# A change to a kernel

A Trainium2 kernel in raw Bass. Each change is traced through the code before it is run; then its result is given, and at the end why.

## The inputs

From the reference program:

~~~python
D_MODEL = 1024
BATCH = 1
SEQ = 512
DEPTH = 1
HEAD_DIM = 128
HEADS_PER_GROUP = 4
DILATION_GROUPS = ((128, 1), (512, 4), (2048, 16))
N_GROUPS = 3
ATT_WIDTH = HEADS_PER_GROUP * HEAD_DIM
QKV_WIDTH = N_GROUPS * ATT_WIDTH
BAND_BLOCK = 128
LRU_WIDTH = D_MODEL
LRU_BLOCKS = 16
LRU_BLOCK_DIM = LRU_WIDTH // LRU_BLOCKS
CONV_WIDTH = 4
LRU_C = 8.0
N_BRANCHES = 2
NORM_EPS = 1e-6
NEG_INF = -1e30
SPLIT_SIZES = (QKV_WIDTH, QKV_WIDTH, QKV_WIDTH, ATT_WIDTH, LRU_WIDTH, LRU_WIDTH, N_BRANCHES * D_MODEL)
IN_WIDTH = 3 * QKV_WIDTH + ATT_WIDTH + 2 * LRU_WIDTH + N_BRANCHES * D_MODEL
DEPTH_2 = 2
GRID_W = 64
CTX_LEN = 256
D_MIX = D_MODEL
N_MIXERS = 4
GROUP_W = D_MIX // N_MIXERS
N_PARTS = 10
D_IN = N_PARTS * GROUP_W
CONV_A_K = 31
DIFF_HEADS = 4
DIFF_DQK = GROUP_W // (2 * DIFF_HEADS)
DIFF_DV = 2 * DIFF_DQK
ROPE_HALF = DIFF_DQK // 2
ROPE_BASE = 10000.0
Q_BLOCK = 128
CHUNK = 128
SG_GROUPS = 4
SG_DIM = GROUP_W // SG_GROUPS
CONV_D_K = 3
D_FF = 4 * D_MODEL
def setup_inputs(seed=0):
    out = dict(first_inputs(seed))
    for name, value in second_inputs(seed + 1).items():
        if name != "x":
            out[name + "_2"] = value
    return out
def setup_inputs(seed=0):
    import zlib
    import numpy as np
    out = dict(_drawn_inputs(seed))
    spreads = {}
    factors = {'b_mod': 3.873,
     'g_pre': 3.011,
     'conv_b': 6.335,
     'b_rg': 60.387,
     'b_ig': 48.782,
     'g_post': 3.747,
     'conv_a_b_2': 8.0,
     'ln_a_g_2': 7.551,
     'ln_a_b_2': 64.0,
     'lam_q1_2': 4.619,
     'lam_k1_2': 6.512,
     'lam_q2_2': 8.0,
     'lam_k2_2': 8.0,
     'subln_g_2': 7.421,
     'sg_ln_g_2': 8.0,
     'sg_ln_b_2': 64.0,
     'sg_b_2': 7.877,
     'norm2_g_2': 4.059}
    for name, (base, spread) in spreads.items():
        noise = np.random.default_rng([zlib.crc32(name.encode()), seed]).standard_normal(out[name].shape)
        drawn = base * np.exp(spread * noise) if base else spread * noise
        out[name] = __import__('jax').numpy.asarray(drawn.astype(out[name].dtype))
    for name, factor in factors.items():
        out[name] = (out[name] * factor).astype(out[name].dtype)
    return out
~~~

## The kernel

This version passes the check below. Parts that the changes do not touch are left out, as marked.

~~~python
import math
from contextlib import ExitStack
import numpy as np
import concourse.bass as bass
from concourse import mybir
F32 = mybir.dt.float32
F32R = mybir.dt.float32r
ACT = mybir.ActivationFunctionType
ALU = mybir.AluOpType
AX_X = mybir.AxisListType.X
P = 128
D = 1024
KT = D // P
T = 512
# ... lines 15 to 19 left out
CW = 256
WF = KT * CW
L2 = 2
GW = 256
TAPS_A = 31
FF = 4096
NFB = FF // D
XPA = TX + 60
XPD = TX + 4
CONV_STEPS = 2 * TAPS_A
# ... lines 30 to 36 stand in the diff
C_MRG = C_GL + N_GL
C_PB = C_MRG + N_MRG
C_ATT = C_PB + N_PB
C_PA = C_ATT + 2 * N_ATT
C_WO = C_PA + N_PA
C_L = C_WO + N_WO
N_WIN, N_WOUT, N_FF = 10, 4, 8 * NFB
HANDED = (C_GL + 1, C_MRG + N_MRG + 1, C_ATT + 1)
N_L = N_WIN + N_WOUT + N_FF
N_CHUNKS = C_L + L2 * N_L
M1, M2 = 3 * KT, 6 * KT
# ... lines 48 to 67 stand in the diff
            take(C_L + N_WIN + N_WOUT + 8 * b + m_, 2 if m_ < 4 else 1)
    assert t == N_MV
    return slots
MV_SLOTS = mv_slots()
# ... lines 72 to 77 left out
VOFF, NV = {}, 0
for _n, _k in VECS:
    VOFF[_n] = (NV, _k)
    NV += _k
class Plan:
    def __init__(self, l):
        self.per = 5 if l == 0 else 4
        self.units = 4 * self.per
        self.cut = 3 * self.per
        self.u0 = 20 * l
        self.a, self.b = (6, 68) if l == 0 else (6, 65)
        self.v_t = 1
        self.mean, self.sums, self.spread, self.turn, self.mix = (53, 56, 57, 60, 62) if l == 0 else (44, 49, 52, 56, 59)
# ... lines 91 to 101 left out
class Map:
    def __init__(self, nc, base):
        self.nc, self.base = nc, ceil32(base)
    def at(self, name, shape, kb, dt=F32):
        n = 4
        for s in shape[1:]:
            n *= s
        assert self.base + int(kb * 1024) + n <= self.nc.sbuf_usable_end, name
        return self.nc.alloc_sbuf_tensor_at(name, list(shape), dt, offset=self.base + int(kb * 1024))
class Chain:
    def __init__(self, eng, sem):
        self.eng, self.sem, self.n = eng, sem, 0
    def link(self, ins):
        ins.then_inc(self.sem, 1)
# ... lines 116 to 130 stand in the diff
            sem(f"{name}_{x}") for x in ("scaled", "high", "shifted", "low"))
def tile(ap, i):
    return ap[:, bass.ds(i, 1), :].rearrange("p o t -> p (o t)")
def build(nc, wst, mst, cbt, vec, xin, cin, gst, cst, msk, rop, row, sgw, sgb, out):
    with ExitStack() as ctx:
# ... lines 136 to 147 stand in the diff
        mvc = m.at("mvc", [P, 2 * M2], 86.0625)
        consts = m.at("consts", [P, 4 * P], 86.5)
        ident, ones, perm = consts[:, 0:P], consts[:, P:2 * P], consts[:, 2 * P:3 * P]
        avg = consts[:, 3 * P:4 * P]
        small = m.at("small", [P, 512], 88.5)
        mask = m.at("mask", [P, 772], 90.5)
        hxh = m.at("hxh", [P, KT, T], 96, F32R)
        hxl = m.at("hxl", [P, KT, T], 112, F32R)
        def vcol(name, j=0, n=None):
            o, k = VOFF[name]
            return vecs[:, o + j:o + (k if n is None else j + n)]
        cols = [0]
        def scol(n):
# ... lines 161 to 168 stand in the diff
        sdx, rsx, sdq, rsq, epsc = scol(4), scol(4), scol(2), scol(2), scol(1)
        nmx, lsum, rsum = scol(2), scol(2), scol(2)
        mod2_0 = cols[0]
# ... lines 172 to 178 left out
        banks = ctx.enter_context(nc.psum_tensor("banks", [P, 8, 512], F32))
        acc = banks[:, 0:4, :].rearrange("p (c b) t -> p c (b t)", c=2)
        aux = banks[:, 4:8, :]
# ... lines 182 to 185 left out
        score = flat[:, 2560:4096]
        y_att = [flat[:, 2048 + 1024 * c:2048 + 1024 * c + TX] for c in range(2)]
# ... lines 188 to 193 stand in the diff
        gates = m.at("gates", [P, 2 * KT, T], 128)
        gate_a = gates[:, 0:KT, :]
        mv_sb = m.at("mv_sb", [P, D], 156)
        mix = gates[:, KT:2 * KT, :]
        uc = m.at("uc", [P, KT, T], 160)
# ... lines 199 to 202 left out
        r_, i_, tau, a_, z_, x_ = (lr[:, k, :] for k in range(6))
        wgate = m.at("wgate", [P, 2, 2 * P], 76)
        qkvg = m.at("qkvg", [P, 2 * N_ATT, T], 160)
        att = m.at("att", [P, 4, T], 76)
        vn = m.at("vn", [P, 12, P], 200)
        s_sb = m.at("s_sb", [P, 2, 768], 48)
        pt = m.at("pt", [P, 2, 768], 54)
        ath = m.at("ath", [P, 4, T], 160, F32R)
        atl = m.at("atl", [P, 4, T], 168, F32R)
        o32 = m.at("o32", [P, KT, T], 176)
        nsq = m.at("nsq", [P, KT, T], 160)
        nt_ = m.at("nt_", [P, 2, T], 192)
# ... lines 215 to 250 left out
        fxl = m.at("fxl", [P, KT, T], 160, F32R)
        fch = m.at("fch", [P, KT, TC], 176, F32R)
# ... lines 253 to 259 stand in the diff
        mv_loaded = [sem(f"mv_loaded{s}") for s in range(MV_RING)]
        mv_used, mv_half = sem("mv_used"), sem("mv_half")
        ld_c1, ld_c2 = sem("ld_c1"), sem("ld_c2")
        acc_ready = [sem(f"acc_ready{c}") for c in range(2)]
        acc_free = [sem(f"acc_free{c}") for c in range(2)]
        silu_c = sem("silu_c")
        mod_cols = sem("mod_cols")
        dve_step = sem("dve_step")
        qk_dram = [nc.dram_tensor(f"qk_parts{l}", (4, 2, P, TX), F32, kind="Internal").ap() for l in range(L2)]
        x_dram = [nc.dram_tensor(f"x_kept{l}", (P, KT, T), F32, kind="Internal").ap() for l in range(L2)]
        qk_kept = [sem(f"qk_kept{b}") for b in range(2)]
        x_kept = sem("x_kept")
        stacked = [sem(f"stacked{b}") for b in range(2)]
        x_back = [sem(f"x_back{b}") for b in range(2)]
        SX = Side(sem, "x_norm", T, aux[:, 3, 0:4], aux[:, 1, 0:T], sdx, rsx, ntx)
        SC = Side(sem, "c_norm", TC, aux[:, 0, 0:2], aux[:, 2, 0:TC], sdq, rsq, ntc)
        eps_set, coefs = sem("eps_set"), sem("coefs")
        ctx_part, x_part, ctx_free, x_free = (sem(x) for x in ("ctx_part", "x_part", "ctx_free", "x_free"))
        u_tap0 = sem("u_tap0")
        g_loaded = [sem(f"g_loaded{s}") for s in range(2)]
# ... lines 280 to 282 left out
        at_vt, at_vn, at_s, at_m, at_nm, at_e, at_p, at_t, at_pt, at_o, at_out = (
            sem(f"at_{x}") for x in ("vt", "vn", "s", "m", "nm", "e", "p", "t", "pt", "o", "out"))
# ... lines 285 to 288 left out
        ld_ctx, ld_vec = sem("ld_ctx"), sem("ld_vec")
# ... lines 290 to 295 left out
        m_mean, m_cen, m_sq, m_st, m_sd, m_rs, m_bc, m_t, m_fin, gelus = (
            sem(f"ln_{x}") for x in ("mean", "cen", "sq", "st", "sd", "rs", "bc", "t", "fin", "gelu"))
# ... lines 298 to 300 left out
        q_s, q_m, q_e, q_w, q_t, q_pt, q_o, q_on = (
            sem(f"diff_{x}") for x in ("s", "m", "e", "w", "t", "pt", "o", "on"))
        o_sq, o_var, o_sd, o_n, o_t = (sem(f"sub_{x}") for x in ("sq", "var", "sd", "n", "t"))
        sg_added = sem("sg_added")
# ... lines 305 to 311 stand in the diff
            n_ff.append(Norm(SX, True))
            c_mix.append(Norm(SC, True))
# ... lines 314 to 317 left out
        def attend(pe, hp):
            base = 8 * hp
            for c in range(2):
                pe.wait_ge(acc_free[c], C_ATT + (hp + 1) * N_ATT)
# ... lines 322 to 369 left out
        def attend_act(act, hp):
            base = 8 * hp
            def exps(u):
                act.wait_ge(at_nm, u + 1)
                act.activation(s_sb[:, u % 2, :], s_sb[:, u % 2, :], ACT.Exp, bias=nmx[:, u % 2:u % 2 + 1],
                               accum_out=lsum[:, u % 2:u % 2 + 1]).then_inc(at_e, 1)
# ... lines 376 to 422 left out
        def layer(pe, l, gemm, norm_sums, norm_spread, wait_low, weights, step):
# ... lines 424 to 426 left out
            nj = 6 if l == 0 else 4
# ... lines 428 to 444 left out
            def scores(v):
                h, j = v // p.per, v % p.per
                st = stack[h % 2]
# ... lines 448 to 671 left out
        def layer_act(act, l, split, norm_square, norm_root, norm_high, mod_shift):
# ... lines 673 to 760 left out
            def scaled(v):
# ... lines 762 to 764 left out
                for e in range(1 if j < 4 else 2):
                    ins = act.activation(onat[:, j + e, 64 * h:64 * h + 64], vals[:, 64 * e:64 * e + 64], ACT.Identity,
                                         scale=drs[:, z + 2 * e:z + 2 * e + 1])
# ... lines 768 to 923 left out
            if l == 0:
# ... lines 925 to 931 stand in the diff
                for k in range(KT):
                    norm_high(SX, n_mix[1], hxh, k, mod_shift(0, k, 0))
# ... lines 934 to 939 left out
        def layer_dve(dve, link, l, split, norm_inverse, norm_scale, modulate, modulation, coefficients):
# ... lines 941 to 943 left out
            nj = wx // P
# ... lines 945 to 958 left out
            def rotate(b):
                src, scale = qk[b], (QSCALE, 1.0)[b]
# ... lines 961 to 975 left out
            def conv(count):
                for _ in range(min(count, CONV_STEPS - taps[0])):
                    tap, c = taps[0] // 2, taps[0] % 2
# ... lines 979 to 982 left out
                    else:
                        dve.wait_ge(conv_step, CONV_STEPS * l + taps[0] - 1)
                        ins = dve.scalar_tensor_tensor(aconv[:, c, 0:wc], gpad[:, c, tap:tap + wc], w,
# ... lines 986 to 988 left out
            for j in range(5):
                n = base + j
                if j == 1:
                    dve.wait_ge(pads, l + 1)
                    for c in range(2):
                        dve.wait_ge(acc_free[c], n + 1)
                        for o, d, w in ((0, 15, T), (T, T + 45, TC))[:2 if two else 1]:
                            ins = dve.tensor_tensor(gpad[:, c, d:d + w], av[:, c, o:o + w], sigt[:, c, o:o + w], ALU.mult)
# ... lines 997 to 1160 left out
            def residual(t, c, part, segs, done):
                for z in segs:
# ... lines 1163 to 1165 left out
                    ins = dve.scalar_tensor_tensor(x_, acc[:, c, o:o + w], small[:, bass.ds(2 * t + g0, 1)], x_,
# ... lines 1167 to 1199 left out
            def ff(b, end=False):
                for i in range(2):
                    for s in range(2):
                        n = 8 * b + (base + 2 * i + s)
                        for c in range(2):
# ... lines 1205 to 1211 left out
                            ins = dve.tensor_tensor(fxl[:, t, :], fsq[:, c, 0:T], fxh[:, t, :].bitcast(F32), ALU.subtract)
                            if two:
                                ins = dve.tensor_tensor(fcl[:, t, :], fsq[:, c, T:TX], fch[:, t, :].bitcast(F32),
# ... lines 1215 to 1218 left out
                for i in range(4):
# ... lines 1220 to 1240 left out
                    if end and two and i == 2:
                        ff_modulation(b, 7)
                        dve.wait_ge(mv_used, N_MV)
            for b in range(NFB):
                ff(b, end=(b == NFB - 1))
        @block.sync
        def _(sync):
# ... lines 1248 to 1263 stand in the diff
                else:
                    sync.wait_ge(x_done, KT)
                sync.dma_start(x_dram[l], xT[:]).then_inc(x_kept, 16)
# ... lines 1267 to 1289 left out
            def bring_back(l, part):
# ... lines 1291 to 1293 left out
                sync.dma_start(xT[:, k, :], x_dram[l][:, k, :]).then_inc(x_back[part], 16)
                if part and l == 0:
                    sync.dma_start(cT[:], cin).then_inc(x_back[1], 16)
            for n in range(N_CHUNKS):
                if n == C_L + N_WIN + N_WOUT:
                    sync.wait_ge(y_lo, KT)
                    sync.dma_start(rows[:], row[1]).then_inc(ld_rows[1], 16)
                    sync.dma_start(rope[:], rop).then_inc(ld_rope[1], 16)
                l, j = divmod(n - C_L, N_L)
                if l >= 0 and j == 0:
# ... lines 1304 to 1310 stand in the diff
                if l >= 0 and j == 3:
                    keep_qk(l, 1)
# ... lines 1313 to 1317 left out
            for k in range(KT):
                sync.wait_ge(x_done, KT + k + 1)
                sync.dma_start(out[:, k, :], xT[:, k, :]).then_inc(stored, 16)
            sync.wait_ge(stored, 16 * KT)
        @block.gpsimd
        def _(pool):
# ... lines 1324 to 1330 stand in the diff
                    pool.wait_ge(SC.shifted, KT * q.m + k + 1)
                    pool.tensor_tensor(hcl[:, k, :], ntc[:, k % 3, :], hch[:, k, :].bitcast(F32), ALU.subtract
                                       ).then_inc(SC.low, 1)
# ... lines 1334 to 1340 stand in the diff
            pool.wait_ge(atl_done, 4)
            pool.dma_start(cT[:], cin).then_inc(ld_ctx, 16)
            add_square(SX, n_post, nsq, 1)
# ... lines 1344 to 1367 left out
        def _(pe):
            def gemm(n, s, rhs, first=False, ready=None, between={}, order=tuple(range(KT)), at=None):
                weights(n)
                steps = [(k, c) for k in order for c in range(2)] if ready else \
                    [(k, c) for c in range(2) for k in order]
                for k, c in steps:
# ... lines 1374 to 1387 stand in the diff
                pe.wait_ge(d.squared, KT * (q.i + 1))
                for j in range(d.nj):
                    last = pe.matmul(d.st[:, j:j + 1], sq[:, slot, j * P:(j + 1) * P], ones[:, 0:1], start=False,
                                     stop=True, skip_group_check=True)
                last.then_inc(d.summed, 1)
# ... lines 1393 to 1396 left out
                                     start=True, stop=True)
                last.then_inc(d.spread, 1)
# ... lines 1399 to 1409 stand in the diff
                        last = pe.matmul(o, w[:, k, c, :], r[part][:, k, :],
                                         start=(k == order[0] and w is wh and part == 0),
# ... lines 1412 to 1422 stand in the diff
                    pe.wait_ge(lru_ri, 2 * j)
                for g in range(2):
                    last = pe.matmul(aux[:, 1 + g, :], wgate[:, j % 2, g * P:(g + 1) * P], tile(uc, j),
# ... lines 1426 to 1428 left out
            for j in range(N_PB):
                gemm(C_PB + j, j % 2, [(bh, bl, 0, T)], at=own_bank,
                     ready=None if j else lambda k: pe.wait_ge(lru_lo, k + 1))
            for hp in range(2):
# ... lines 1433 to 1445 stand in the diff
                    if c < 2:
                        pe.wait_ge(acc_free[c], n)
# ... lines 1448 to 1454 left out
                    last.then_inc(pa_ready if c < 2 else acc_ready[c % 2], 1)
# ... lines 1456 to 1477 left out
            for l in range(L2):
                layer(pe, l, gemm, norm_sums, norm_spread, wait_low, weights, step)
            norm_sums(SX, n_fin, nsqf)
            norm_spread(SX, n_fin)
# ... lines 1482 to 1500 stand in the diff
                act.wait_ge(d.summed, q.i + 1)
                act.activation(d.sd, d.st, ACT.Sqrt, bias=epsc, scale=1.0 / D).then_inc(d.rooted, 1)
            def norm_high(d, q, hi, k, shift):
                act.wait_ge(d.scaled, KT * q.m + k + 1)
                act.activation(hi[:, k, :], d.nt[:, k % 3, :], ACT.Identity, bias=shift).then_inc(d.high, 1)
                if d is SC:
                    act.wait_ge(d.high, KT * q.m + k + 1)
                    act.activation(d.nt[:, k % 3, :], d.nt[:, k % 3, :], ACT.Identity, bias=shift).then_inc(d.shifted, 1)
# ... lines 1509 to 1542 stand in the diff
                    for c in range(2):
                        act.wait_ge(acc_ready[c], 2 * i + s + C_GL + 1)
                        act.activation(tile(sg, 4 * i + 2 * s + c), own_bank(s, c), ACT.Silu
# ... lines 1546 to 1548 left out
            def merged(j):
                for c in range(2):
                    act.wait_ge(acc_ready[c], C_MRG + j + 1)
                    if j == N_MRG - 1:
                        act.wait_ge(mv_used, MV_SLOTS[C_MRG - 1][-1] + 1)
# ... lines 1554 to 1628 left out
            for l in range(L2):
                layer_act(act, l, split, norm_square, norm_root, norm_high, mod_shift)
        @block.vector
        def _(dve):
# ... lines 1633 to 1648 stand in the diff
                        if t > M1:
                            dve.wait_ge(mv_half, t - M1)
                        dve.scalar_tensor_tensor(out, w, 1.0, c2[:, 0], ALU.mult, ALU.mult,
                                                 accum_out=mvc[:, col:col + 1]).then_inc(mv_half, 1)
                        dve.scalar_tensor_tensor(w, w, 1.0, c2[:, 1], ALU.mult, ALU.mult,
                                                 accum_out=mvc[:, col + 1:col + 2]).then_inc(mv_used, 1)
            def norm_inverse(d, q):
                dve.wait_ge(d.rooted, q.i + 1)
                dve.reciprocal(d.rs, d.sd).then_inc(d.inverted, 1)
            def norm_scale(d, q, src, k, scale):
                if k == 0:
                    dve.wait_ge(d.spread, q.i + 1)
                if k >= 3:
                    dve.wait_ge(d.low, KT * q.m + k - 2)
                dve.scalar_tensor_tensor(d.nt[:, k % 3, :], src[:, k, :], scale, d.bc, ALU.mult, ALU.mult
                                         ).then_inc(d.scaled, 1)
            def norm_low(d, q, hi, lo, k, shift):
                dve.wait_ge(d.high, KT * q.m + k + 1)
                dve.scalar_tensor_tensor(lo[:, k, :], d.nt[:, k % 3, :], shift, hi[:, k, :].bitcast(F32),
                                         ALU.add, ALU.subtract).then_inc(d.low, 1)
# ... lines 1669 to 1679 left out
            def coefficients(l):
                link(dve.tensor_tensor(mod2, mvc[:], vcol(f"ada_b{l}"), ALU.add))
                for i, g in enumerate(("n1g", "n2g")):
                    o = 2 * KT * (3 * i + 1)
# ... lines 1684 to 1696 stand in the diff
            link(dve.tensor_tensor(l_z, l_z, l_e, ALU.mult))
            link(dve.tensor_tensor(l_z2, l_z, l_z, ALU.mult))
            link(dve.tensor_scalar(l_q, l_z2, 1.0 / 19, None, ALU.mult))
            for d in range(17, 1, -2):
                link(dve.scalar_tensor_tensor(l_q, l_q, 1.0 / d, l_z2, ALU.add, ALU.mult))
            link(dve.scalar_tensor_tensor(l_q, l_q, 1.0, l_z, ALU.add, ALU.mult))
# ... lines 1703 to 1744 stand in the diff
                dve.wait_ge(lru_ta, 2 * j + 2)
                link(dve.tensor_tensor(z_, a_, a_, ALU.mult))
                dve.scalar_tensor_tensor(z_, z_, 1.0, tau, ALU.add, ALU.mult).then_inc(lru_z, 1)
# ... lines 1748 to 1753 left out
                dve.tensor_tensor(tile(bl, j), x_, tile(bh, j).bitcast(F32), ALU.subtract).then_inc(lru_lo, 1)
            split(C_MRG + N_MRG + 1)
            for i in range(0, N_PB // 2):
                for s in range(2):
                    for c in range(2):
                        dve.wait_ge(acc_ready[c], 2 * i + s + C_PB + 1)
                        g = tile(gates, 4 * i + (KT + 2 * s + c))
                        dve.tensor_tensor(g, own_bank(s, c), g, ALU.mult).then_inc(acc_free[c], 1)
                    split(2 * i + s + C_PB + 2)
                    modulation(MV_SLOTS[2 * i + s + C_PB])
            for hp in range(2):
                n0 = C_ATT + hp * N_ATT
                for i in range(0, N_ATT // 2 - 1):
                    for s in range(2):
                        n = 2 * i + s + n0
# ... lines 1769 to 1784 stand in the diff
                dve.tensor_tensor(atl[:, k, :], att[:, k, :], ath[:, k, :].bitcast(F32), ALU.subtract
                                  ).then_inc(atl_done, 1)
            for j in range(N_PA):
                for c in range(4):
                    t = 4 * j + c
                    dve.wait_ge(pa_ready if c < 2 else acc_ready[c % 2], 2 * j + c + 1 if c < 2 else C_PA + j + 1)
                    ins = dve.tensor_tensor(nt_[:, t % 2, :], acc[:, c % 2, 0:T], gate_a[:, t, :], ALU.mult)
                    ins.then_inc(pa_free if c < 2 else acc_free[c % 2], 1)
                    dve.wait_ge(pa_free if c < 2 else acc_free[c % 2], 2 * j + c + 1 if c < 2 else C_PA + j + 1)
                    dve.tensor_tensor(mix[:, t, :], mix[:, t, :], nt_[:, t % 2, :], ALU.add).then_inc(mix_done, 1)
# ... lines 1795 to 1798 left out
            for j in range(N_WO):
                n = C_WO + j
                for c in range(2):
                    dve.wait_ge(SX.squared, KT * n_post.i + 2 * j + c + 1)
# ... lines 1803 to 1806 left out
                if j == 1:
                    norm_inverse(SC, c_mix[0])
                if j == 2:
                    modulate(SC, c_mix[0], cT, hch, hcl, 0, 1, turns=range(4, KT + 1))
            norm_inverse(SX, n_post)
            dve.wait_ge(SX.spread, n_post.i + 1)
            for k in range(KT + 1):
                if k < KT:
                    if k > 1:
                        dve.wait_ge(x_done, k - 1)
                    dve.scalar_tensor_tensor(nt_[:, k % 2, :], o32[:, k, :], r1[:, k:k + 1], SX.bc, ALU.mult, ALU.mult
# ... lines 1818 to 1839 left out
def layout(inp):
# ... lines 1841 to 1844 left out
    for hp in range(2):
# ... lines 1846 to 1862 left out
    cbt = [np.broadcast_to(r, (P, D)) for r in (inp["c"][0], inp["c_2"][0], inp["c_ctx_2"])]
# ... lines 1864 to 1879 left out
    gst = np.zeros((KT, P, 2, P), np.float32)
# ... lines 1881 to 1897 left out
def tables():
    ident = np.eye(P, dtype=np.float32)
    ones = np.ones((P, P), np.float32)
# ... lines 1901 to 1904 left out
    cst = np.concatenate([ident, ones, perm, np.full((P, P), 1.0 / GW, np.float32)], 1)
# ... lines 1906 to 1911 left out
    msk = np.concatenate([band, np.zeros((P, 1)), g1, g2], 1).astype(np.float32)
# ... lines 1913 to 1933 left out
~~~

## The check

Each version is built for the chip and then run in the instruction-level simulator with its race detector on. The run must end, and the outputs must be finite and agree with the reference within bounds. A version can fail by a data race, a semaphore race, a deadlock, NaN or inf, wrong values, a read of memory that it has not written, or a refusal by the build. The simulator fills memory that was never written with NaN and refuses most reads of bytes that still belong to an earlier tile. The race detector takes semaphore waits and drains, with what follows from them, as order. Queue order serves between TensorE's matmuls and transposes, except in the row-tile case below; on another engine it does not order a compute instruction's write after an earlier compute instruction's read, whatever the distance. It also counts as data races, when nothing orders them, two engines on one PSUM bank and 32-partition quadrant, reads included; two matmuls from different row tiles of one tiling mode into one bank and quadrant; and two Pool instructions in which different Q7 cores both read or both write the same 16 partitions, the cores being counted from each operand's start partition. A wait on an engine's compute instruction covers its earlier compute instructions. Most reads of SBUF or PSUM bytes last written under another tensor's name are refused, padding included.

## Change 1, to the kernel above

~~~diff
--- before.py
+++ after.py
@@ -30,7 +30,6 @@
 QSCALE = 32 ** -0.5
 W_IN_ORDER = (0, 1, 2, 3, 4, 6, 5, 8, 9, 7)
 Y_ORDER = (4, 5, 6, 7, 0, 1, 2, 3)
-N_SMALL = 3 * 16
 N_U, N_GL, N_MRG, N_PB, N_ATT, N_PA, N_WO = 4, 4, 8, 4, 10, 2, 4
 C_U = 0
 C_GL = C_U + N_U
@@ -48,20 +47,25 @@
 N_MV = M1 + L2 * M2
 MV_RING = 3
 W_RING = 3
+N_FIRST = 3
+def w_place(n):
+    return n if n < 5 else n % W_RING
+def mv_tile(t):
+    return t // 2 + (0 if t % 2 else KT) if t < 2 * KT else t
 def mv_slots():
     slots, t = {}, 2 * KT
     def take(n, count):
         nonlocal t
         slots[n] = range(t, t + count)
         t += count
-    for n in range(C_U, C_U + N_U):
-        take(n, 2)
     for n in range(C_GL, C_GL + N_GL):
         take(n, 3)
     for n in range(C_PB, C_PB + N_PB):
         take(n, 3)
     for n in range(C_ATT, C_ATT + N_ATT - 2):
         take(n, 3)
+    for n in range(C_ATT + N_ATT, C_ATT + 2 * N_ATT - 2):
+        take(n, 1)
     assert t == M1 + M2
     for b in range(NFB):
         for m_ in range(8):
@@ -116,15 +120,16 @@
         self.n += 1
         self.eng.wait_ge(self.sem, self.n)
 class Norm:
-    def __init__(self, side, modulates):
-        self.i, self.m = side.norms, side.modulating
+    def __init__(self, side, modulates, added=True):
+        self.i, self.m, self.a = side.norms, side.modulating, (KT - 2) * side.adding
         side.norms += 1
         side.modulating += modulates
+        side.adding += added
 class Side:
     def __init__(self, sem, name, w, st, bc, sd, rs, nt):
         self.w, self.nj = w, w // P
         self.st, self.bc, self.sd, self.rs, self.nt = st, bc, sd, rs, nt
-        self.norms = self.modulating = 0
+        self.norms = self.modulating = self.adding = 0
         self.squared, self.added, self.summed, self.rooted, self.inverted, self.spread = (
             sem(f"{name}_{x}") for x in ("squared", "added", "summed", "rooted", "inverted", "spread"))
         self.scaled, self.high, self.shifted, self.low = (
@@ -136,12 +141,16 @@
         m = Map(nc, nc.sbuf_base)
         def sem(name):
             return ctx.enter_context(nc.semaphore(name))
-        raw = [m.at(f"raw{s}", [P, WF], 8 * s) for s in range(W_RING)]
-        wlo = [m.at(f"wlo{s}", [P, WF], 8 * s, F32R) for s in range(W_RING)]
-        whi = [m.at(f"whi{s}", [P, WF], 24 + 8 * s, F32R) for s in range(2)]
+        places = (0, 8, 16, 136, 192)
+        raw = [m.at(f"raw{s}", [P, WF], kb) for s, kb in enumerate(places)]
+        wlo = [m.at(f"wlo{s}", [P, WF], kb, F32R) for s, kb in enumerate(places)]
+        whi = [m.at(f"whi{s}", [P, WF], kb, F32R) for s, kb in enumerate((24, 32, 40, 144))]
+        raw_f = m.at("raw_f", [P, N_FIRST, WF], 0)
+        wlo_f = m.at("wlo_f", [P, N_FIRST, WF], 0, F32R)
+        whi_f = m.at("whi_f", [P, N_FIRST, WF], 24, F32R)
         c2b = m.at("c2b", [P, 2, D], 40)
         mvr = m.at("mvr", [P, MV_RING, D], 48)
-        c1b = m.at("c1b", [P, D], 176)
+        c1b = m.at("c1b", [P, D], 200)
         xT = m.at("xT", [P, KT, T], 60)
         cT = m.at("cT", [P, KT, TC], 76)
         vecs = m.at("vecs", [P, NV], 84)
@@ -161,8 +170,7 @@
             cols[0] += n
             return small[:, cols[0] - n:cols[0]]
         mod1 = scol(24)
-        a1, r1 = scol(8), scol(8)
-        sp0 = cols[0]
+        a1, a1_0, r1 = scol(8), scol(8), scol(8)
         sp, nsp = scol(8), scol(8)
         l_abs, l_e, l_z, l_z2, l_q, l_m = (scol(8) for _ in range(6))
         varc, sdc, rsc = scol(8), scol(8), scol(8)
@@ -188,6 +196,8 @@
         mv_ps = aux[:, 1:3, :].rearrange("p a b -> p (a b)")
         ps_st = aux[:, 3, 0:16]
         def own_bank(n, c):
+            if n in (2, 3):
+                return aux[:, 2 * c + n - 2, :]
             return acc[:, c, T * (n % 2):T * (n % 2) + T]
         auxf = aux.rearrange("p a b -> p (a b)")
         bcast = aux[:, 1:3, :].rearrange("p a b -> p (a b)")
@@ -253,7 +263,9 @@
         fcl = m.at("fcl", [P, KT, TC], 184, F32R)
         relu = m.at("relu", [P, 2, TX], 192)
         fsq = m.at("fsq", [P, 2, TX], 198)
-        ld_small = sem("ld_small")
+        ld_const, ld_x, ld_mask = sem("ld_const"), sem("ld_x"), sem("ld_mask")
+        w_first, first_hi, first_lo = sem("w_first"), sem("first_hi"), sem("first_lo")
+        w_next = [sem(f"w_next{s}") for s in range(2)]
         w_loaded = [sem(f"w_loaded{s}") for s in range(W_RING)]
         w_hi = sem("w_hi")
         w_lo = sem("w_lo")
@@ -305,7 +317,7 @@
         f_relu, f_hi, f_sq, f_lo = (sem(f"ff_{x}") for x in ("relu", "hi", "sq", "lo"))
         qk_hi, qk_lo = sem("qk_hi"), sem("qk_lo")
         stored = sem("stored")
-        n_pre, n_post = Norm(SX, True), Norm(SX, False)
+        n_pre, n_post = Norm(SX, True, added=False), Norm(SX, False)
         n_mix, n_ff, c_mix, c_ff = [], [], [], []
         for l in range(L2):
             n_mix.append(Norm(SX, True))
@@ -925,7 +937,7 @@
                 for c in range(2):
                     act.wait_ge(x_free, c + 1)
                     if c:
-                        act.wait_ge(SX.added, (KT - 2) * n_mix[1].i + 1)
+                        act.wait_ge(SX.added, n_mix[1].a + 1)
                     act.activation(nsq3[:, 1 if c else KT - 2, :], xT[:, KT - 2 + c, :], ACT.Square).then_inc(SX.squared, 1)
                 norm_root(SX, n_mix[1])
                 act.wait_ge(coefs, 3)
@@ -1248,16 +1260,24 @@
             def load_mv(t):
                 if t >= MV_RING:
                     sync.wait_ge(mv_used, t - MV_RING + 1)
-                sync.dma_start(mvr[:, t % MV_RING, :], mst[t]).then_inc(mv_loaded[t % MV_RING], 16)
+                sync.dma_start(mvr[:, t % MV_RING, :], mst[mv_tile(t)]).then_inc(mv_loaded[t % MV_RING], 16)
             def load_w(n):
-                if n >= W_RING:
-                    sync.wait_ge(acc_ready[1], n - W_RING + 1)
+                sync.wait_ge(acc_ready[1], n - W_RING + 1)
                 sync.dma_start(raw[n % W_RING][:], wst[n]).then_inc(w_loaded[n % W_RING], 16)
             for t in range(2 * KT):
                 load_mv(t)
-                if t in (7, 11):
-                    load_w(t // 4 - 1)
-            load_w(2)
+                if t % 2:
+                    f = slice(CW * (t // 2), CW * (t // 2) + CW)
+                    sync.dma_start(raw_f[:, :, f], wst[0:N_FIRST, :, f].rearrange("n p f -> p n f")).then_inc(w_first, 16)
+            for n in (N_FIRST, N_FIRST + 1):
+                sync.dma_start(raw[n][:], wst[n]).then_inc(w_next[n - N_FIRST], 16)
+            sync.wait_ge(acc_ready[1], N_FIRST)
+            sync.dma_start(raw[5 % W_RING][:], wst[5]).then_inc(w_loaded[5 % W_RING], 16)
+            for v in range(2):
+                sync.dma_start(c2b[:, v, :], cbt[1 + v]).then_inc(ld_c2, 16)
+            for j in range(2):
+                sync.dma_start(wgate[:, j, :], gst[j]).then_inc(g_loaded[j], 16)
+            sync.dma_start(mask[:], msk).then_inc(ld_mask, 16)
             def keep_x(l):
                 if l:
                     sync.wait_ge(x_free, 2)
@@ -1304,7 +1324,7 @@
                     keep_x(l)
                 for t in MV_SLOTS.get(n, ()):
                     load_mv(t)
-                if n + W_RING < N_CHUNKS:
+                if 5 < n + W_RING < N_CHUNKS:
                     load_w(n + W_RING)
                 if l >= 0 and j == 2:
                     keep_qk(l, 0)
@@ -1324,7 +1344,7 @@
             def add_square(d, q, sq, k):
                 pool.wait_ge(d.squared, KT * q.i + k + 1)
                 if k > 1:
-                    pool.wait_ge(d.added, (KT - 2) * q.i + k - 1)
+                    pool.wait_ge(d.added, q.a + k - 1)
                 pool.tensor_tensor(sq[:, 0, :], sq[:, 0, :], sq[:, k, :], ALU.add).then_inc(d.added, 1)
             def context_low(q, turns=range(KT)):
                 for k in turns:
@@ -1334,7 +1354,6 @@
             def add_squares(d, q, sq):
                 for k in range(1, KT - 1):
                     add_square(d, q, sq, k)
-            add_squares(SX, n_pre, nsq)
             pool.wait_ge(at_out, 16)
             pool.dma_start(rope[:], rop).then_inc(ld_rope[0], 16)
             pool.dma_start(rows[:], row[0]).then_inc(ld_rows[0], 16)
@@ -1374,14 +1393,14 @@
                     if (c, k) in between:
                         between[c, k]()
                     if k == order[0] and not first:
-                        pe.wait_ge(acc_free[c], n if at is None or n in HANDED else n - 1)
+                        pe.wait_ge(acc_free[c], n if at is None or n in HANDED else n - 3 if n < 6 else n - 1)
                     if ready and c == 0:
                         ready(k)
                     last = step(n, s, k, c, rhs, order, at and (lambda r: at(n, c)))
                     if k == order[-1]:
                         last.then_inc(acc_ready[c], 1)
             def norm_sums(d, q, sq, slot=KT - 1):
-                pe.wait_ge(d.added, (KT - 2) * (q.i + 1))
+                pe.wait_ge(d.added, q.a + KT - 2)
                 for j in range(d.nj):
                     pe.matmul(d.st[:, j:j + 1], sq[:, 0, j * P:(j + 1) * P], ones[:, 0:1], start=(j == 0), stop=False,
                               skip_group_check=True)
@@ -1399,11 +1418,11 @@
             def wait_low(d, q, k):
                 pe.wait_ge(d.low, KT * q.m + k + 1)
             def weights(n):
-                pe.wait_ge(w_hi, n + 1)
-                pe.wait_ge(w_lo, n + 1)
+                pe.wait_ge(w_hi, n + 1 - N_FIRST)
+                pe.wait_ge(w_lo, n + 1 - N_FIRST)
             def step(n, s, k, c, rhs, order=(0, KT - 1), at=None):
                 wh = whi[s][:].rearrange("p (k c f) -> p k c f", k=KT, f=P)
-                wl = wlo[n % W_RING][:].rearrange("p (k c f) -> p k c f", k=KT, f=P)
+                wl = wlo[w_place(n)][:].rearrange("p (k c f) -> p k c f", k=KT, f=P)
                 for w, part in ((wh, 0), (wh, 1), (wl, 0)):
                     for r in rhs:
                         o = at(r) if at else acc[:, c, r[2]:r[2] + r[3]]
@@ -1412,11 +1431,25 @@
                                          stop=(k == order[-1] and w is wl))
                 return last
             HX = [(hxh, hxl, 0, T)]
-            pe.wait_ge(ld_small, N_SMALL)
-            norm_sums(SX, n_pre, nsq)
+            pe.wait_ge(ld_const, 16)
+            for k in range(KT):
+                pe.wait_ge(SX.squared, k + 1)
+                for j in range(SX.nj):
+                    last = pe.matmul(SX.st[:, j:j + 1], nsq[:, k, j * P:(j + 1) * P], ones[:, 0:1],
+                                     start=(k == 0 and j == 0), stop=(k == KT - 1), skip_group_check=True)
+            last.then_inc(SX.summed, 1)
             norm_spread(SX, n_pre)
-            for n in range(C_MRG):
-                gemm(n, n % 2, HX, first=(n < 2), ready=None if n else lambda k: wait_low(SX, n_pre, k), at=own_bank)
+            for k in range(KT):
+                pe.wait_ge(first_lo, k + 1)
+                wait_low(SX, n_pre, k)
+                for n in range(N_FIRST):
+                    for c in range(2):
+                        last = step(n, n, k, c, HX, at=lambda r: own_bank(n, c))
+                        if k == KT - 1:
+                            last.then_inc(acc_ready[c], 1)
+            gemm(N_FIRST, N_FIRST, HX, first=True, at=own_bank)
+            for n in range(N_FIRST + 1, C_MRG):
+                gemm(n, n % 2, HX, at=own_bank)
             for j in range(N_MRG):
                 pe.wait_ge(g_loaded[j % 2], 16 * (j // 2) + 16)
                 if j:
@@ -1433,13 +1466,12 @@
                 for i in range(0, N_ATT // 2):
                     for s in range(2):
                         gemm(C_ATT + hp * N_ATT + 2 * i + s, s, HX, at=own_bank)
-                pe.wait_ge(mv_used, M1 + M2)
+                pe.wait_ge(mv_used, MV_SLOTS[C_ATT + (hp + 1) * N_ATT - 3][-1] + 1)
                 attend(pe, hp)
             pe.wait_ge(atl_done, 4)
             for j in range(N_PA):
                 n = C_PA + j
-                pe.wait_ge(w_hi, n + 1)
-                pe.wait_ge(w_lo, n + 1)
+                weights(n)
                 wh = whi[n % 2][:].rearrange("p (k c f) -> p k c f", k=4, f=P)
                 wl = wlo[n % W_RING][:].rearrange("p (k c f) -> p k c f", k=4, f=P)
                 for c in range(4):
@@ -1482,19 +1514,18 @@
         @block.scalar
         def _(act):
             act.dma_start(c1b[:], cbt[0]).then_inc(ld_c1, 16)
+            act.dma_start(consts[:], cst).then_inc(ld_const, 16)
+            for i in range(4):
+                act.dma_start(xT[:, 2 * i:2 * i + 2, :], xin[:, 2 * i:2 * i + 2, :]).then_inc(ld_x, 16)
             act.dma_start(vecs[:], vec).then_inc(ld_vec, 16)
-            act.dma_start(xT[:], xin).then_inc(ld_small, 16)
-            act.dma_start(consts[:], cst).then_inc(ld_small, 16)
-            act.dma_start(mask[:], msk).then_inc(ld_small, 16)
-            for j in range(2):
-                act.dma_start(wgate[:, j, :], gst[j]).then_inc(g_loaded[j], 16)
-            for v in range(2):
-                act.dma_start(c2b[:, v, :], cbt[1 + v]).then_inc(ld_c2, 16)
             def split(n):
-                act.wait_ge(w_loaded[n % W_RING], 16 * (n // W_RING) + 16)
-                if n > 1:
-                    act.wait_ge(acc_ready[1], n - 1)
-                act.activation(whi[n % 2][:], raw[n % W_RING][:], ACT.Copy).then_inc(w_hi, 1)
+                if n < 5:
+                    act.wait_ge(w_next[n - N_FIRST], 16)
+                else:
+                    act.wait_ge(w_loaded[n % W_RING], 16 * ((n - 5) // W_RING) + 16)
+                if n > N_FIRST:
+                    act.wait_ge(acc_ready[1], n - 1 if n > 5 else n - 3)
+                act.activation(whi[n % 2 if n > N_FIRST else n][:], raw[w_place(n)][:], ACT.Copy).then_inc(w_hi, 1)
             def norm_square(d, src, sq, k):
                 act.activation(sq[:, k, :], src[:, k, :], ACT.Square).then_inc(d.squared, 1)
             def norm_root(d, q):
@@ -1509,34 +1540,47 @@
             def mod_shift(part, k, z):
                 o = mod2_0 + 2 * (3 * KT * part + k) + z
                 return small[:, o:o + 1]
+            def first_high(k):
+                f = slice(CW * k, CW * k + CW)
+                act.wait_ge(w_first, 16 * k + 16)
+                act.activation(whi_f[:, :, f], raw_f[:, :, f], ACT.Copy).then_inc(first_hi, 1)
+            def mod_column(k):
+                act.wait_ge(mv_used, 2 * k + 1)
+                act.activation(a1[:, k:k + 1], mvc[:, KT + k:KT + k + 1], ACT.Identity, bias=a1_0[:, k:k + 1],
+                               scale=vcol("g_pre", k, 1)).then_inc(mod_cols, 1)
+                act.wait_ge(mv_used, 2 * k + 2)
+                act.activation(mod1[:, k:k + 1], mvc[:, k:k + 1], ACT.Identity, bias=vcol("b_mod", k, 1)
+                               ).then_inc(mod_cols, 1)
             act.wait_ge(ld_c1, 16)
             act.activation(c1b[:], c1b[:], ACT.Silu).then_inc(silu_c, 1)
-            act.wait_ge(ld_small, N_SMALL)
+            for k in range(KT):
+                act.wait_ge(ld_x, 16 * (k // 2) + 16)
+                norm_square(SX, xT, nsq, k)
+            act.wait_ge(eps_set, 1)
+            norm_root(SX, n_pre)
+            first_high(0)
             act.wait_ge(ld_vec, 16)
+            act.wait_ge(eps_set, 2)
+            mod_column(0)
             for k in range(KT):
-                norm_square(SX, xT, nsq, k)
-            for s in range(2):
-                split(s)
+                if k + 1 < KT:
+                    first_high(k + 1)
+                    mod_column(k + 1)
+                act.wait_ge(mod_cols, 2 * k + 2)
+                norm_high(SX, n_pre, hxh, k, mod1[:, k:k + 1])
+            split(N_FIRST)
+            for n in range(N_U):
+                for c in range(2):
+                    t = 2 * n + c
+                    act.wait_ge(acc_ready[c], n + 1)
+                    act.activation(tile(uc, t), own_bank(n, c), ACT.Identity, bias=vcol("conv_b", t, 1),
+                                   scale=vcol("conv_w", 4 * t, 1)).then_inc(u_tap0, 1)
+                if n in (0, 2):
+                    split(4 + n // 2)
             act.activation(l_abs, vcol("lru"), ACT.Abs).then_inc(lru_e, 1)
             act.wait_ge(lru_e, 1)
             act.activation(l_e, l_abs, ACT.Exp, scale=-1.0).then_inc(lru_e, 1)
-            act.wait_ge(eps_set, 1)
-            norm_root(SX, n_pre)
-            act.wait_ge(mod_cols, 1)
-            for k in range(KT):
-                norm_high(SX, n_pre, hxh, k, mod1[:, k:k + 1])
-            for i in range(0, N_U // 2):
-                for s in range(2):
-                    for c in range(2):
-                        t = 2 * s + c
-                        act.wait_ge(acc_ready[c], 2 * i + s + 1)
-                        act.activation(tile(uc, 4 * i + t), own_bank(s, c), ACT.Identity,
-                                       bias=vecs[:, bass.ds(4 * i + (VOFF["conv_b"][0] + t), 1)],
-                                       scale=vecs[:, bass.ds(16 * i + (VOFF["conv_w"][0] + 4 * t), 1)]
-                                       ).then_inc(u_tap0, 1)
-                    split(2 * i + s + 2)
             act.wait_ge(ld_c2, 32)
-            act.wait_ge(mv_used, M1)
             act.activation(c2b[:], c2b[:], ACT.Silu).then_inc(silu_c, 1)
             for i in range(0, N_GL // 2):
                 for s in range(2):
@@ -1633,16 +1677,18 @@
             chain = Chain(dve, dve_step)
             link = chain.link
             def split(n):
-                r = n % W_RING
-                dve.wait_ge(w_hi, n + 1)
-                dve.tensor_tensor(wlo[r][:], raw[r][:], whi[n % 2][:].bitcast(F32), ALU.subtract).then_inc(w_lo, 1)
+                r = w_place(n)
+                dve.wait_ge(w_hi, n + 1 - N_FIRST)
+                dve.tensor_tensor(wlo[r][:], raw[r][:], whi[n % 2 if n > N_FIRST else n][:].bitcast(F32), ALU.subtract
+                                  ).then_inc(w_lo, 1)
             def modulation(tiles, out=mv_ps):
                 for t in tiles:
                     r = t % MV_RING
                     dve.wait_ge(mv_loaded[r], 16 * (t // MV_RING) + 16)
                     if t < M1:
+                        col = mv_tile(t)
                         dve.scalar_tensor_tensor(mvr[:, r, :], mvr[:, r, :], 1.0, c1b[:], ALU.mult, ALU.mult,
-                                                 accum_out=mvc[:, t:t + 1]).then_inc(mv_used, 1)
+                                                 accum_out=mvc[:, col:col + 1]).then_inc(mv_used, 1)
                     else:
                         col = 2 * ((t - M1) % M2)
                         w, c2 = mvr[:, r, :], c2b[:]
@@ -1684,13 +1730,50 @@
                     dve.scalar_tensor_tensor(coef[i], mod2[:, o:o + 2 * KT], 1.0, vcol(f"{g}{l}"), ALU.add, ALU.mult
                                              ).then_inc(coefs, 1)
                     dve.wait_ge(coefs, 2 * l + i + 1)
+            def first_low(k):
+                f = slice(CW * k, CW * k + CW)
+                dve.wait_ge(first_hi, k + 1)
+                dve.tensor_tensor(wlo_f[:, :, f], raw_f[:, :, f], whi_f[:, :, f].bitcast(F32), ALU.subtract
+                                  ).then_inc(first_lo, 1)
             dve.memset(epsc, EPS).then_inc(eps_set, 1)
             for c in range(2):
                 dve.memset(lam_p[:, c:c + 1], 0.0).then_inc(f_sq, 1)
             dve.wait_ge(silu_c, 1)
-            modulation(range(2 * KT))
-            for s in range(2):
-                split(s)
+            modulation(range(4))
+            dve.wait_ge(ld_vec, 16)
+            dve.scalar_tensor_tensor(a1_0, vcol("b_mod", KT, KT), 1.0, vcol("g_pre"), ALU.add, ALU.mult).then_inc(eps_set, 1)
+            norm_inverse(SX, n_pre)
+            first_low(0)
+            for k in range(KT):
+                dve.wait_ge(mod_cols, 2 * k + 1)
+                norm_scale(SX, n_pre, xT, k, a1[:, k:k + 1])
+                if k == 0:
+                    first_low(1)
+                elif k + 1 < KT:
+                    modulation((2 * k + 2,))
+                norm_low(SX, n_pre, hxh, hxl, k, mod1[:, k:k + 1])
+                if 0 < k < KT - 1:
+                    modulation((2 * k + 3,))
+                    first_low(k + 1)
+            split(N_FIRST)
+            def convolved(n):
+                for c in range(2):
+                    t = 2 * n + c
+                    dve.wait_ge(u_tap0, t + 1)
+                    for tap in range(1, 4):
+                        o = tile(uc, t)[:, tap:T]
+                        ins = dve.scalar_tensor_tensor(o, own_bank(n, c)[:, 0:T - tap], vcol("conv_w", 4 * t + tap, 1), o,
+                                                       ALU.mult, ALU.add)
+                        if tap < 3:
+                            link(ins)
+                        else:
+                            ins.then_inc(acc_free[c], 1)
+            convolved(0)
+            split(4)
+            convolved(1)
+            convolved(2)
+            split(5)
+            convolved(3)
             dve.wait_ge(lru_e, 2)
             link(dve.tensor_scalar(l_z2, l_e, 2.0, None, ALU.add))
             link(dve.reciprocal(l_z, l_z2))
@@ -1703,42 +1786,14 @@
             link(dve.tensor_scalar(l_m, vcol("lru"), -8.0, 0.0, ALU.mult, ALU.max))
             link(dve.scalar_tensor_tensor(sp, l_q, 16.0, l_m, ALU.mult, ALU.add))
             dve.tensor_scalar(nsp, sp, -1.0, None, ALU.mult).then_inc(lru_sp, 1)
-            dve.wait_ge(ld_vec, 16)
-            dve.wait_ge(mv_used, 2 * KT)
-            link(dve.tensor_tensor(mod1[:, 0:2 * KT], mvc[:, 0:2 * KT], vcol("b_mod", 0, 2 * KT), ALU.add))
-            dve.scalar_tensor_tensor(a1, mod1[:, KT:2 * KT], 1.0, vcol("g_pre"), ALU.add, ALU.mult
-                                     ).then_inc(mod_cols, 1)
-            norm_inverse(SX, n_pre)
-            dve.wait_ge(mod_cols, 1)
-            for k in range(KT + 1):
-                if k < KT:
-                    norm_scale(SX, n_pre, xT, k, a1[:, k:k + 1])
-                if k > 0:
-                    norm_low(SX, n_pre, hxh, hxl, k - 1, mod1[:, k - 1:k])
-            for i in range(N_U // 2):
-                for s in range(2):
-                    for c in range(2):
-                        t = 2 * s + c
-                        dve.wait_ge(u_tap0, 4 * i + t + 1)
-                        for tap in range(1, 4):
-                            o = tile(uc, 4 * i + t)[:, tap:T]
-                            ins = dve.scalar_tensor_tensor(
-                                o, own_bank(s, c)[:, 0:T - tap], vecs[:, bass.ds(16 * i + (VOFF["conv_w"][0] + 4 * t + tap), 1)],
-                                o, ALU.mult, ALU.add)
-                            if tap < 3:
-                                link(ins)
-                            else:
-                                ins.then_inc(acc_free[c], 1)
-                    split(2 * i + s + 2)
-                    modulation(MV_SLOTS[2 * i + s])
-            dve.wait_ge(mv_used, M1)
-            link(dve.tensor_tensor(mod1[:, 2 * KT:3 * KT], mvc[:, 2 * KT:3 * KT], vcol("b_mod", 2 * KT, KT), ALU.add))
-            dve.tensor_tensor(r1, mod1[:, 2 * KT:3 * KT], vcol("g_post"), ALU.mult).then_inc(mod_cols, 1)
             dve.wait_ge(silu_c, 2)
             for i in range(0, N_GL // 2):
                 for s in range(2):
                     split(2 * i + s + C_GL + 2)
                     modulation(MV_SLOTS[2 * i + s + C_GL], mv_sb[:])
+            dve.wait_ge(mv_used, M1)
+            link(dve.tensor_tensor(mod1[:, 2 * KT:3 * KT], mvc[:, 2 * KT:3 * KT], vcol("b_mod", 2 * KT, KT), ALU.add))
+            dve.tensor_tensor(r1, mod1[:, 2 * KT:3 * KT], vcol("g_post"), ALU.mult).then_inc(mod_cols, 1)
             for j in range(N_MRG):
                 if j:
                     split(C_MRG + j + 1)
@@ -1769,16 +1824,17 @@
                         dve.wait_ge(acc_ready[1], n + 1)
                         dve.tensor_copy(tile(qkvg, 4 * i + 2 * s + 1), own_bank(n, 1)).then_inc(acc_free[1], 1)
                         split(n + 2)
-                        if hp == 0:
-                            modulation(MV_SLOTS[n])
+                        modulation(MV_SLOTS[n])
                 n = n0 + N_ATT - 2
                 dve.wait_ge(acc_ready[1], n + 1)
                 dve.tensor_copy(qkvg[:, 2 * (N_ATT - 2) + 1, :], own_bank(n, 1)).then_inc(acc_free[1], 1)
                 split(n + 2)
                 split(n + 3)
-                if hp == 0:
+                if hp:
                     dve.wait_ge(mv_used, M1 + M2)
                     coefficients(0)
+                else:
+                    dve.wait_ge(ld_mask, 16)
                 attend_dve(dve, link, hp)
             for k in range(4):
                 dve.wait_ge(ath_done, k + 1)
~~~

### Trace

1. The diff, hunk by hunk.
   - Constants: `N_SMALL` goes. `N_FIRST`, `w_place`, `mv_tile` and new `mv_slots` arrive. `Norm`/`Side` gain `adding`.
   - SBUF: `raw`/`wlo` at KB 0, 8, 16, 136, 192; `whi` at 24, 32, 40, 144; new tensors `raw_f`, `wlo_f` at 0 and `whi_f` at 24; `c1b` to 200. `a1_0` is added.
   - PSUM: `own_bank` for n 2, 3 uses `aux`.
   - Semaphores: `ld_small` is replaced by `ld_const`, `ld_x`, `ld_mask`; `w_first`, `first_hi`, `first_lo`, `w_next` are new.
   - Sync: strips of the first three chunks, chunks 3 to 5, then `c2b`, `wgate`, `mask`.
   - Pool: the pre-norm `add_squares` goes.
   - PE: `acc_free` thresholds, the `weights` offset, norm sums by matmul, three chunks interleaved over k.
   - ScalarE: DMA order, `split`, `first_high`, `mod_column`, tap-0 loop.
   - VectorE: `split`, `first_low`, interleaved modulation, `convolved`, moved `r1`; coefficients at hp 1.

2. Does `mv_slots` still reach its asserted total? t starts at 16. GL adds 12 (28), PB adds 12 (40), the first attention half adds 24 (64), the second adds 8 (72). M1 + M2 = 24 + 48 = 72, so the assert holds.

3. Do the weight slots stay free of overwrite? `load_w(6)` waits for `acc_ready[1]` at 4 and fills raw[0], last used by chunk 0. `load_w(7)` waits for 5 and `load_w(8)` for 6; raw[2] was used by chunk 5. Loads into slot 2 are chunks 5 and 8, and `split` waits for 16*(0)+16 = 16 and 16*(1)+16 = 32. `split(4)` writes whi[0] after `acc_ready[1]` reaches 1, `split(5)` writes whi[1] after 2, `split(6)` writes whi[0] after 5, when chunk 4 is done. These close. whi[2] (40 to 48) shares bytes with `c2b`, whose load waits for `acc_ready[1]` at 3, after chunk 2.

4. Are the thresholds of the next chunks right? Chunk 3 uses `aux` banks 1 and 3 with `first=True`. Chunk 4 waits for `acc_free[c]` at 4 - 3 = 1, released by `convolved(0)`, and chunk 5, which is in `HANDED`, for 5, which takes `convolved(3)` and ScalarE's Silu of chunk 4. They return to the banks of chunks 0 and 1. Chunk 2 uses `aux` banks 0 and 2, chunk 3 banks 1 and 3. The broadcast `SX.bc` lies in `aux[:, 1]` and the statistics in `aux[:, 3]`; chunk 3 starts after `low` reaches 8, behind every `norm_scale`, and after `rooted` through `spread`. That closes.

5. Who writes the bytes that the first matmuls read, and under which name? Sync writes `raw_f[:, :, f]`. ScalarE writes `whi_f[:, :, f]` in `first_high`, and VectorE writes `wlo_f[:, :, f]` in `first_low`, reading `raw_f` and `whi_f`. Those three are consistent. PE then calls `step(n, n, k, c, HX, ...)`, where `wh = whi[s][:]` and `wl = wlo[w_place(n)][:]`. For n = 0 these are tensors `whi0` at 24 KB and `wlo0` at 0 KB. `whi_f` and `wlo_f` are separate allocations over the same addresses, not views of `whi0` and `wlo0`.
   - Do the bytes agree? Strip k of chunk n is at 8 KB * n + 1024 * k bytes, which is where `wh[:, k, c, :]` reads. The layout is right.
   - Does any instruction write `whi0` or `wlo0` before the read? `split(4)` and `split(6)` are the first, both after chunk 0. So the last writer's name is `whi_f`, and the check refuses a read of bytes last written under another tensor's name.

6. Does that matmul get to run? For k = 0 PE waits for `first_lo` at 1 and `SX.low` at 1. ScalarE: squares, root, `first_high(0)`, `mod_column(0)` with `mv_used` at 2, then `first_high(1)` and `mod_column(1)` with `mv_used` at 4, then `norm_high` for k = 0. VectorE: `modulation(range(4))` gives `mv_used` = 4, then `a1_0`, inverse, `first_low(0)`, `norm_scale` 0, `first_low(1)`, `norm_low` 0. PE's sums and spread need only `ld_const`, `squared` and `inverted`. So both waits are met, and the first product, with `wh[:, 0, 0, :]`, executes.

7. Does the interleaving continue past k = 0? ScalarE at k = 1 runs `first_high(2)` and `mod_column(2)`, which waits for `mv_used` at 5 and then at 6, before `norm_high` for k = 1. VectorE at k = 1 runs `norm_scale`, `modulation((4,))` giving `mv_used` = 5, then `norm_low`, which waits for `SX.high` at 2. Tile 5, the sixth increment, comes from `modulation((2 * k + 3,))` after that `norm_low`. ScalarE needs 6 to give `high` = 2, and VectorE needs `high` = 2 to give 6. Only VectorE increments `mv_used`, and both queues are strict FIFO, as the Trainium skill's page "TensorE: Matmul & The Clock Gate" says. This is a real cycle on every schedule.

8. Which comes first? The cycle blocks ScalarE and VectorE at k = 1. PE's k = 0 matmuls are already enabled by `low` = 1 and `first_lo` = 1, and depend on nothing in the cycle. A simulator that runs ready work to the end executes them before it can report that nothing moves.

9. Remaining places. `mod_column` reads `a1_0` after `eps_set` reaches 2 and `vecs` after `ld_vec`; mod tiles go through `mv_tile`: t = 0 gives column 8 and t = 1 column 0, matching `mvc[:, KT + k]` and `mvc[:, k]`. The matmul sums start the bank once, at k = 0, j = 0, and later columns overwrite cleared bits, as the Trainium skill's page "PSUM — Partial Sum Buffer" describes. `mask` is waited for by VectorE at hp 0.

10. Two faults stand, both certain. The read of `whi0`/`wlo0` bytes written as `whi_f`/`wlo_f` is met at k = 0; the `mv_used`/`high` cycle is met at k = 1. The forecast is a refused read at PE's first product of chunk 0, with the deadlock as the alternative if that read is let through.

Verdict before the run: it reads memory that it has not written, or goes out of bounds (chance of passing: 3 in 100).

### Result

The version failed with a semaphore race.

~~~text
SemaphoreRace: Activation (I-12212) waits for semaphore $101 ld_x >= 16, which can be met by Activation (I-12204) (incremented it to 16) and also by Activation (I-12207) (incremented it to 64): on hardware the wait may pass after either.
~~~

## Trying a fix

The message names two ACT-queue loads of `xT` quarters, bringing `ld_x` to 16 and to 64. All four are issued before any wait, so `ld_x >= 16` does not identify the first. The change's split of `xin` over one semaphore set this off. `w_first` repeats it: `mv_used` paces the strips, but not each behind the one before it. Each load must follow its predecessor's count; pacing adds no semaphore. Steps 5 and 7 found two further faults: PE must read `whi_f` and `wlo_f`, and `mod_column(k + 1)` must follow `norm_high`. Recounting shows another: tile 64 goes to `mvr[1]`, KB 52 to 56, shared with `s_sb` and `pt`. Its load is issued once the first attention half's last chunk is ready, while `attend` may still run; it must await the next chunk.

~~~diff
--- before.py
+++ after.py
@@ -1269,4 +1269,6 @@
                 if t % 2:
                     f = slice(CW * (t // 2), CW * (t // 2) + CW)
+                    if t > 1:
+                        sync.wait_ge(w_first, 16 * (t // 2))
                     sync.dma_start(raw_f[:, :, f], wst[0:N_FIRST, :, f].rearrange("n p f -> p n f")).then_inc(w_first, 16)
             for n in (N_FIRST, N_FIRST + 1):
@@ -1323,4 +1325,6 @@
                 if l >= 0 and j == 0:
                     keep_x(l)
+                if n == C_ATT + N_ATT:
+                    sync.wait_ge(acc_ready[1], n + 1)
                 for t in MV_SLOTS.get(n, ()):
                     load_mv(t)
@@ -1422,6 +1426,6 @@
                 pe.wait_ge(w_lo, n + 1 - N_FIRST)
             def step(n, s, k, c, rhs, order=(0, KT - 1), at=None):
-                wh = whi[s][:].rearrange("p (k c f) -> p k c f", k=KT, f=P)
-                wl = wlo[w_place(n)][:].rearrange("p (k c f) -> p k c f", k=KT, f=P)
+                wh = (whi_f[:, n, :] if n < N_FIRST else whi[s][:]).rearrange("p (k c f) -> p k c f", k=KT, f=P)
+                wl = (wlo_f[:, n, :] if n < N_FIRST else wlo[w_place(n)][:]).rearrange("p (k c f) -> p k c f", k=KT, f=P)
                 for w, part in ((wh, 0), (wh, 1), (wl, 0)):
                     for r in rhs:
@@ -1516,6 +1520,5 @@
             act.dma_start(c1b[:], cbt[0]).then_inc(ld_c1, 16)
             act.dma_start(consts[:], cst).then_inc(ld_const, 16)
-            for i in range(4):
-                act.dma_start(xT[:, 2 * i:2 * i + 2, :], xin[:, 2 * i:2 * i + 2, :]).then_inc(ld_x, 16)
+            act.dma_start(xT[:, 0:2, :], xin[:, 0:2, :]).then_inc(ld_x, 16)
             act.dma_start(vecs[:], vec).then_inc(ld_vec, 16)
             def split(n):
@@ -1555,5 +1558,8 @@
             act.activation(c1b[:], c1b[:], ACT.Silu).then_inc(silu_c, 1)
             for k in range(KT):
-                act.wait_ge(ld_x, 16 * (k // 2) + 16)
+                if k % 2 == 0:
+                    act.wait_ge(ld_x, 16 * (k // 2) + 16)
+                    if k + 2 < KT:
+                        act.dma_start(xT[:, k + 2:k + 4, :], xin[:, k + 2:k + 4, :]).then_inc(ld_x, 16)
                 norm_square(SX, xT, nsq, k)
             act.wait_ge(eps_set, 1)
@@ -1566,7 +1572,8 @@
                 if k + 1 < KT:
                     first_high(k + 1)
-                    mod_column(k + 1)
                 act.wait_ge(mod_cols, 2 * k + 2)
                 norm_high(SX, n_pre, hxh, k, mod1[:, k:k + 1])
+                if k + 1 < KT:
+                    mod_column(k + 1)
             split(N_FIRST)
             for n in range(N_U):
~~~

Each later `ld_x` or `w_first` increment now follows the increments that the earlier wait counted. At k = 1 `norm_high` no longer needs the sixth `mv_used`, and VectorE then supplies it. The first products read the names that were written, and tile 64 is loaded after the first `attend`. The main risk lies in left-out lines: where `ntx` stands beside the new weight places, or an old `mod_cols` threshold. No semaphore or space is added. Chance of passing: 62 in 100.

The patched version failed with a data race.

~~~text
RaceCondition: Single-core race (core 0)
WRITE(raw4_53) without proper synchronization with prior op READ(ntx_96) which is DVE instruction #36, but this WRITE is only synchronized with DVE instructions through #35. The current op is SDMA packets on HWDGE queue of SP (qSPDynamicHW) engines 0,1,2,3,4,5,6,7,8,9,10,11,12,13,14,15 (#25 on engine 0).
Prior Instruction I-14317 : DVE TensorScalarPtr wait:S[x_norm_high]>=6 out=[dt.float32r@hxl_77_set+2560:[[4096, 128], [1, 512]]] in=[dt.float32@ntx_96_set+1024:[[1536, 128], [1, 512]], dt.float32@small_74_set+5:[[512, 128], [1, 1]], dt.float32@hxh_76_set+2560:[[4096, 128], [1, 512]]] op0=AluOpType.add reverse0=False op1=AluOpType.subtract reverse1=False apply_transpose=False is_tensor_scalar_addr=False is_scalar_tensor_tensor=True is_tensor_tensor_scan=False negate_second_output=False  update:S[x_norm_low]++1
[cut]
~~~

### A second try, on top of the first

The first try's `ld_x` race is gone, and its causes are not contradicted; another fault that it hid now shows. The SP queue's load writes `raw4` over bytes of `ntx`, which DVE instruction #36 still reads; the load is ordered only behind #35. #36 is `norm_low` at k = 5: it waits for `x_norm_high` at 6 and reads slot 2, at offset 1024. The last `mv_used` wait of Sync before this load is for tile 15, at 13. Tile 12 gives it, just before that `norm_low`. The change placed chunk 4 at KB 192 and issued its load with no wait of its own. The load needs `SX.low` at 8: it covers the last `norm_low` and, through `high`, ScalarE's reads. Another address would rest on left-out places. The message is cut after the prior instruction.

~~~diff
--- before.py
+++ after.py
@@ -1273,4 +1273,6 @@
                     sync.dma_start(raw_f[:, :, f], wst[0:N_FIRST, :, f].rearrange("n p f -> p n f")).then_inc(w_first, 16)
             for n in (N_FIRST, N_FIRST + 1):
+                if n > N_FIRST:
+                    sync.wait_ge(SX.low, KT)
                 sync.dma_start(raw[n][:], wst[n]).then_inc(w_next[n - N_FIRST], 16)
             sync.wait_ge(acc_ready[1], N_FIRST)
~~~

`SX.low` reaches 8 only after every read and write of `ntx` in the first norm. All tiles and strips those steps need are issued before this wait, so it adds no cycle, and chunk 4 is needed only later. Later `low` increments come from the same engine after these. What remains is overlap between other new places and left-out tensors, `c1b` at KB 200 among them, or an order in the second attention half. Chance of passing: 66 in 100.

The patched version passed the check.

The run confirms that the version as patched passes, but no chip ran it. The patches cure the `ld_x`, `w_first` and `raw4` faults; no run reported the one on `w_first`. They give up overlap: at most one `xT` quarter and one weight strip is in flight, and chunk 4's load waits until `SX.low` is 8. Sync's later loads lose nothing by that wait: they already waited for `acc_ready[1]` at 3, which comes after `SX.low` is 8. The name, `mod_column` and tile 64 hunks were never tested alone; the last rests partly on left-out lines of `attend`.

## Why change 1 failed

A wait for a count below the total of DMA increments is sound only if the increments it did not count are ordered after the wait, or after those that it counted. Before the change `ld_small` was waited for only at its full 48, and each slot of `w_loaded` was refilled behind `acc_ready[1]`.

A chip could be harmed. The page "DMA: Bandwidth & Descriptors" says that up to 16 engines finish independently, and that with two DMAs in flight on one semaphore, early completions of the later one can fill the count. `norm_square` could then read `xT` before it has landed, and `first_high` a strip of `raw_f`.

The second fault has another rule: a load into bytes shared with a live tensor must be ordered after the compute engines' last earlier read and last earlier write of those bytes, whatever the names. Before the change weights were loaded only at KB 0, 8 and 16, so no weight load could reach `ntx`. On a chip the load could overwrite a value that `norm_low` had yet to read.

The trace in hindsight. Step 1 lists `ld_x` and `w_first`, but no later step tests their counts. Step 6 passes over ScalarE's "squares", which begin with `act.wait_ge(ld_x, 16 * (k // 2) + 16)`, as if 16 meant that the first load was complete. Step 5 likewise takes the strips of `raw_f` as landed.

Step 8 ranked only the faults it had found; this wait precedes the first matmul. Step 10 counts two faults and forecasts a refused read, but the run stopped at the `ld_x` wait. No step compares the load of tile 64 into `mvr[1]` with `s_sb` and `pt`, which share its bytes while the first `attend` may run; no run reported that one.

Step 3 checks `c2b` against `whi[2]`, but not what lay at KB 136 and 192. The line that places `ntx` is left out, so the page could show that chunk 4's load had no wait of its own, but not which bytes it met.

The cycle in step 7 follows from the code, but no run reported it. The patched version lacks it, since `norm_high` now precedes `mod_column(k + 1)`.

Step 5's read of `whi0` and `wlo0`, written as `whi_f` and `wlo_f`, breaks the checker's stated name rule, but no run reported it either. The patched version reads `whi_f` and `wlo_f`. The bytes agree, so that fault is the checker's only.

To carry over. When a change cuts a load into pieces that are in flight together on one semaphore, check every wait below the full total. Each piece waited for on its own needs its own semaphore, or a wait that holds the next issue back. When a load gets a new place or is issued earlier, find the last read and the last write of every tensor on those bytes.
